# A change to a kernel

A Trainium2 kernel in Tile. Each change is traced through the code before it is run; then its result is given, and at the end why.

## The inputs

From the reference program:

~~~python
D_MODEL = 1024
BATCH = 1
SEQ = 1024
DEPTH = 1
DEC_BATCH = 1
DEC_SEQ = 32
PAST_LEN = 128
CHUNK = 64
N_PAST_CHUNKS = 8
ATT_HEADS = 8
ATT_HEAD_DIM = 64
ATT_WIDTH = ATT_HEADS * ATT_HEAD_DIM
MAX_REL = 256
REL_SIZE = MAX_REL + CHUNK
M_HEADS = 4
M_HEAD_DIM = 128
M_WIDTH = M_HEADS * M_HEAD_DIM
CONV_W = 4
D_FF = -(-8 * D_MODEL // (3 * 256)) * 256
IN_WIDTH = 3 * ATT_WIDTH + 4 * M_WIDTH + 2 * M_HEADS + 2 * D_MODEL
EPS = 1e-6
NEG = -1e30
kernel_name = 'hybrid_stream_bandattn_mlstm_step'
_drawn_inputs = setup_inputs
def setup_inputs(seed: int = 0) -> dict:
    key = jax.random.key(seed)
    ks = jax.random.split(key, 32)
    f32 = jnp.float32
    D = D_MODEL
    def nrm(k, shape, scale):
        return jax.random.normal(k, shape, f32) * scale
    pc = min(N_PAST_CHUNKS * CHUNK, PAST_LEN)
    b_if = jnp.concatenate([
        nrm(ks[14], (DEPTH, M_HEADS), 0.1),
        jnp.linspace(3.0, 6.0, M_HEADS, dtype=f32)[None, :] + nrm(ks[15], (DEPTH, M_HEADS), 0.1),
    ], axis=-1)
    return {
        'x_prompt': nrm(ks[0], (BATCH, SEQ, D), 1.0),
        'x_sample': nrm(ks[1], (DEC_BATCH, DEC_SEQ, D), 1.0),
        'cache_k': nrm(ks[2], (DEPTH, DEC_BATCH, pc, ATT_HEADS, ATT_HEAD_DIM), 1.0),
        'cache_v': nrm(ks[3], (DEPTH, DEC_BATCH, pc, ATT_HEADS, ATT_HEAD_DIM), 1.0),
        'state_conv': nrm(ks[4], (DEPTH, DEC_BATCH, CONV_W - 1, 2 * M_WIDTH), 1.0),
        'state_C': nrm(ks[5], (DEPTH, DEC_BATCH, M_HEADS, M_HEAD_DIM, M_HEAD_DIM), 1.0),
        'state_n': nrm(ks[6], (DEPTH, DEC_BATCH, M_HEADS, M_HEAD_DIM), 1.0),
        'state_m': nrm(ks[7], (DEPTH, DEC_BATCH, M_HEADS), 1.0),
        'c_prompt': nrm(ks[8], (BATCH, D), 1.0),
        'c_sample': nrm(ks[9], (DEC_BATCH, D), 1.0),
        'w_ada': nrm(ks[10], (DEPTH, D, 6 * D), 0.5 * D ** -0.5),
        'b_ada': nrm(ks[11], (DEPTH, 6 * D), 0.02),
        'g_mix': 1.0 + nrm(ks[12], (DEPTH, D), 0.02),
        'w_in': nrm(ks[13], (DEPTH, D, IN_WIDTH), D ** -0.5),
        'b_if': b_if,
        'conv_w': nrm(ks[16], (DEPTH, CONV_W, 2 * M_WIDTH), CONV_W ** -0.5),
        'conv_b': nrm(ks[17], (DEPTH, 2 * M_WIDTH), 0.02),
        'rel_bias': nrm(ks[18], (DEPTH, ATT_HEADS, REL_SIZE), 0.5),
        'mh_gain': 1.0 + nrm(ks[19], (DEPTH, M_WIDTH), 0.02),
        'w_br_att': nrm(ks[20], (DEPTH, ATT_WIDTH, D), ATT_WIDTH ** -0.5),
        'w_br_mlstm': nrm(ks[21], (DEPTH, M_WIDTH, D), M_WIDTH ** -0.5),
        'w_out': nrm(ks[22], (DEPTH, D, D), D ** -0.5),
        'g_ffn': 1.0 + nrm(ks[23], (DEPTH, D), 0.02),
        'w_gate_up': nrm(ks[24], (DEPTH, D, 2 * D_FF), D ** -0.5),
        'w_down': nrm(ks[25], (DEPTH, D_FF, D), D_FF ** -0.5),
        'g_final': 1.0 + nrm(ks[26], (D,), 0.02),
    }
def setup_inputs(seed=0):
    import zlib
    import numpy as np
    out = dict(_drawn_inputs(seed))
    spreads = {}
    factors = {'cache_k': 3.1, 'rel_bias': 4.908, 'mh_gain': 28.668, 'g_ffn': 8.0, 'g_final': 7.47}
    for name, (base, spread) in spreads.items():
        noise = np.random.default_rng([zlib.crc32(name.encode()), seed]).standard_normal(out[name].shape)
        drawn = base * np.exp(spread * noise) if base else spread * noise
        out[name] = jnp.asarray(drawn.astype(out[name].dtype))
    for name, factor in factors.items():
        out[name] = (out[name] * factor).astype(out[name].dtype)
    return out
~~~

## The kernel

This version passes the check below. Parts that the changes do not touch are left out, as marked.

~~~python
from contextlib import ExitStack
import concourse.bass as bass
import concourse.tile as tile
from concourse import mybir
from concourse.masks import make_identity
from concourse._compat import with_exitstack
F32 = mybir.dt.float32
F32R = mybir.dt.float32r
BF16 = mybir.dt.bfloat16
AF = mybir.ActivationFunctionType
ALU = mybir.AluOpType
ENG = mybir.EngineType
PSUM = bass.MemoryType.PSUM
DRAM = bass.MemoryType.DRAM
P = 128
D = 1024
S = 1024
TS = 32
T = S + TS
NT = 352
TILES = [(0, NT), (NT, 2 * NT), (2 * NT, 3 * NT)]
KD = D // P
H = 8
DH = 64
MH = 4
DFF = 2816
NF = DFF // P
EPS = 1e-6
# ... lines 29 to 34 stand in the diff
R_ADA, R_GMIX, R_GFFN, R_GAIN, R_CW, R_CB, R_C = 0, 48, 56, 64, 68, 100, 108
PASSES = ((0, 0), (1, 0), (0, 1))
def col_segments(lo, hi):
    out = []
    if lo < S:
        out.append((0, lo, min(hi, S)))
    if hi > S:
        out.append((1, max(lo, S), hi))
    return out
class Weights:
    def __init__(self):
        self.blocks = []
        self.loaded = self.split_n = self.done = 0
        self.ahead = 2
    def add(self, block):
        self.blocks.append(block)
    def advance(self):
        blocks = self.blocks
        n = len(blocks)
# ... lines 54 to 60 stand in the diff
            elif self.loaded < min(n, self.split_n + 3):
                x = blocks[self.loaded]
                x[3] = x[0]()
                self.loaded += 1
            else:
                return
    def use(self, w):
        self.advance()
        assert any(w is x for x in self.blocks[self.done:self.split_n])
        return w[3]
    def used(self, w):
        w[2] -= 1
class Side:
    def __init__(self):
        self.jobs = []
        self.later = []
    def start(self, gen, steps, ticks, delay=0):
        job = [gen, steps / ticks, -delay * steps / ticks]
        self.jobs.append(job)
        return job
    def step(self, job):
        try:
            next(job[0])
            return True
        except StopIteration:
            self.jobs.remove(job)
            return False
    def tick(self):
        for job in list(self.jobs):
            job[2] += job[1]
            while job[2] >= 1.0 and job in self.jobs:
                job[2] -= 1.0
                self.step(job)
    def drain(self, job):
        while job in self.jobs:
            self.step(job)
    def flush(self, n=1 << 30):
        while self.later and n:
            self.later.pop(0)()
            n -= 1
@with_exitstack
def hybrid_stream_step(
    ctx: ExitStack,
# ... lines 104 to 106 left out
    mh_gain, w_br_att, w_br_mlstm, w_out, g_ffn, w_gate_up, w_down, g_final,
# ... lines 108 to 110 left out
):
    nc = tc.nc
    dbg = dbg or {}
    pe, act, dve, pool, sp = nc.tensor, nc.scalar, nc.vector, nc.gpsimd, nc.sync
    xp, xs_in = x_prompt[0], x_sample[0]
    w_in, w_ada, w_out, w_down = w_in[0], w_ada[0], w_out[0], w_down[0]
    w_bra, w_brm, w_gu = w_br_att[0], w_br_mlstm[0], w_gate_up[0]
    cp = ctx.enter_context(tc.tile_pool(name="const", bufs=1))
    slots = ctx.enter_context(tc.tile_pool(name="slots", bufs=16))
    wraw = ctx.enter_context(tc.tile_pool(name="wraw", bufs=3))
# ... lines 121 to 128 stand in the diff
    def nm(s):
        uid[0] += 1
        return f"{s}_{uid[0]}"
    def slot(shape, dt=F32):
        return slots.tile(shape, dt, tag="s", name=nm("s"))
    def tmpt(shape=(P, T), dt=F32):
        return tmp.tile(list(shape), dt, tag="t", name=nm("t"))
    def mmt():
        return mm.tile([P, 512], F32, tag="mm", name=nm("mm"))
    def ps_s():
        return ps.tile([P, 1024], F32, tag="S", name=nm("psS"))
    def ps_t():
        return ps.tile([P, 1024], F32, tag="PT", name=nm("psT"))
    def ps_v():
        return ps.tile([P, 512], F32, tag="pv", name=nm("psV"))
    def f(ap):
        return ap.bitcast(F32)
    side = Side()
    W = Weights()
# ... lines 148 to 153 left out
    prow = tmpt((P, P))
# ... lines 155 to 164 left out
    for i in range(KD):
        if i % 2 == 0:
            xt = slot([P, 2, D])
# ... lines 168 to 171 left out
    xsm = slot([TS, D])
# ... lines 173 to 179 left out
    def param_cols():
        pt = ps_v()
        pe.transpose(pt[:, :NR], prow[:NR], ident[:NR, :NR])
        dve.tensor_copy(cols, pt[:, :NR])
        act.activation(csil, cols[:, R_C:R_C + 16].rearrange("p (c k) -> p c k", c=2), AF.Silu)
# ... lines 185 to 190 left out
    def bcast_cols(dst, col, widths, base):
        at, i = base, 0
# ... lines 193 to 217 left out
    def square_sum(i):
        n = P if i < 8 else TS
        src = xtok[i] if i < 8 else xsm
# ... lines 221 to 223 left out
        pt = mmt()
# ... lines 225 to 236 left out
        pt = mmt()
# ... lines 238 to 254 left out
    def first_ada():
        for k in range(KD):
# ... lines 257 to 271 left out
            elif k > 1:
                for j in ((0,), (1,), (), (), (2, 3), (4,))[k - 2]:
                    normalised(j)
                if k == 5:
                    W.advance()
    sh1 = cp.tile([P, 2, KD], F32, name="sh1")
    s1 = cp.tile([P, 2, KD], F32, name="s1")
    def first_mod():
        arow = slot([4, 2048])
        act.activation(arow[:, :1024], psA[0][:4], AF.Copy)
        dve.tensor_copy(arow[:, 1024:], psA[1][:4])
        pt = ps_v()
# ... lines 284 to 286 left out
        for i, x in enumerate((sh1, s1)):
            bs = slice(8 * i, 8 * i + 8)
            dve.tensor_tensor(x, p3[:, 0:2, bs], bc2(cols[:, R_ADA + 8 * i:R_ADA + 8 * i + 8]), op=ALU.add)
            dve.tensor_tensor(x, p3[:, 2:4, bs], x, op=ALU.add)
        dve.tensor_scalar(s1, s1, 1.0, None, op0=ALU.add)
        dve.tensor_tensor(s1, s1, bc2(cols[:, R_GMIX:R_GMIX + 8]), op=ALU.mult)
    hs = []
    def first_h(j):
        h = slot([P, 2, T], F32R)
        hp = tmpt()
        for c, a, b in col_segments(0, T):
            act.activation(h[:, 0, a:b], xns[j][:, a:b], AF.Identity, bias=sh1[:, c, j:j + 1],
                           scale=s1[:, c, j:j + 1])
            pool.tensor_scalar(hp[:, a:b], xns[j][:, a:b], s1[:, c, j:j + 1], sh1[:, c, j:j + 1],
                               op0=ALU.mult, op1=ALU.add)
        dve.tensor_tensor(h[:, 1], hp, f(h[:, 0]), op=ALU.subtract)
        hs.append(h)
    def wsplit_tile():
        return wsp.tile([P, 2, 4, P], F32R, tag="wsp", name=nm("wsp"))
    def split_to(dst, src):
        act.activation(dst[:, 0], src, AF.Copy)
        dve.tensor_tensor(dst[:, 1], src, f(dst[:, 0]), op=ALU.subtract)
    def weight(parts, nk, uses=3, home=None):
        def load():
            raw = wraw.tile([P, KD, P], F32, tag="wraw", name=nm("wraw"))
            k = 0
            for src in parts:
                n = src.shape[0] // P
                sp.dma_start(raw[:, k:k + n], src.rearrange("(k p) c -> p k c", p=P))
                k += n
            return raw
        def split(raw):
            if home is slots:
                t = slot([P, 2, KD, P], F32R)
                wt = [t[:, :, :4], t[:, :, 4:]]
            else:
                wt = [wsplit_tile() for _ in range(0, nk, 4)]
            for i, t in enumerate(wt):
# ... lines 325 to 331 stand in the diff
        n = len(xt)
        for k in range(n):
            for q, (a, b) in enumerate(PASSES):
                pe.matmul(pt[:, :hi - lo], wt[(w0 + k) // 4][:, a, (w0 + k) % 4], xt[k][:, b, lo:hi],
                          start=(k == 0 and q == 0), stop=(k == n - 1 and q == 2))
            if k % 2 == 0 and k:
                side.flush(1)
            if k % 2 == 1:
                side.tick()
        if last:
            W.used(w)
        return pt[:, :hi - lo]
    def first_units(w):
        wt = W.use(w)
        pts = [mmt() for _ in TILES]
        for k in range(KD):
# ... lines 348 to 350 left out
            for pt, (lo, hi) in zip(pts, TILES):
                for q, (a, b) in enumerate(PASSES):
                    pe.matmul(pt[:, :hi - lo], wt[k // 4][:, a, k % 4], hs[k][:, b, lo:hi],
                              start=(k == 0 and q == 0), stop=(k == KD - 1 and q == 2))
        for _ in TILES:
            W.used(w)
        return [pt[:, :hi - lo] for pt, (lo, hi) in zip(pts, TILES)]
    gp_cm = tc.tile_pool(name="gates", bufs=1)
    gp = gp_cm.__enter__()
    att_cm = tc.tile_pool(name="att", bufs=2)
    ap_ = att_cm.__enter__()
    ya_d = dr.tile([4, P, T], F32, name="ya_d")
    rb_d = dr.tile([H, P, FLEN], F32, name="rb_d")
    g_d = dr.tile([16, P, T], F32, name="g_d")
    m_d = dr.tile([NC, P], F32, name="m_d")
    def w_cols(c0):
        return weight([w_in[:, c0:c0 + P]], KD)
    plan = []
    att_q, att_k, att_v, vst_t, kf_t, vf_t = {}, {}, {}, {}, {}, {}
    def k_block(hp):
        w = w_cols(KA + hp * P)
        def run():
            kt = att_k[hp] = slot([P, 2, T], F32R)
            kf = ap_.tile([P, T - 512], F32, tag="kf", name=nm("kf"), bufs=1)
            first = first_units(w) if hp == 0 else None
            for t, (lo, hi) in enumerate(TILES):
                pt = first[t] if hp == 0 else unit(w, 0, hs, lo, hi)
                split_to(kt[:, :, lo:hi], pt)
                a = max(lo, 512)
                if a < hi:
                    act.activation(kf[:, a - 512:hi - 512], pt[:, a - lo:], AF.Copy)
            W.advance()
            side.later += [lambda: None, lambda: k_tail(hp, kf), lambda: sample_tail(kf[:, 512:], new_k_s, hp)]
# ... lines 384 to 386 left out
        pt = mmt()
# ... lines 388 to 391 left out
        pt = mmt()
# ... lines 393 to 412 left out
    def split_heads(dst, src, eng=None):
        hi, lo = (dst[:, :, :, 0], dst[:, :, :, 1]) if len(dst.shape) == 5 else (dst[:, :, 0], dst[:, :, 1])
# ... lines 415 to 418 left out
        dve.tensor_tensor(lo, src, f(hi), op=ALU.subtract)
    def v_tail(hp, vf, g):
        if g == 0:
            att_v[hp] = slot([P, KD, 2, 2, DH], F32R)
        pt = mmt()
        for i in range(4):
            c0 = (g * 4 + i) * P
# ... lines 426 to 448 left out
    def gate_block(g, j):
        w = w_cols((GA, GM)[g] + j * P)
        def run():
            raw = tmpt()
# ... lines 453 to 469 left out
        pt = mmt()
# ... lines 471 to 484 left out
    def attention(hp):
# ... lines 486 to 490 left out
        def scores(it):
# ... lines 492 to 499 left out
            if qi < 8:
                n, q0 = P, qi * P
                k0 = max(0, q0 - 512)
                w = q0 + P - k0
                parts = [(0, 0, w)] if w <= 512 else [(0, 0, w // 2), (512, w // 2, w)]
# ... lines 505 to 589 left out
    GT9 = gp.tile([P, NB, 8], F32, name="gates9")
# ... lines 591 to 604 left out
    def mlstm_setup():
# ... lines 606 to 613 left out
        scr = tmpt((24, P))
        sp.dma_start(scr, state_conv[0, 0].rearrange("j (r c) -> (j r) c", c=P))
        pt = mmt()
# ... lines 617 to 619 left out
    def vm_block(pr):
        wd = 256 + (8 if pr == 0 else 0)
        def load():
            raw = slot([P, KD, 264])
            sp.dma_start(raw[:, :, :256],
                         w_in[:, VM + pr * 256:VM + (pr + 1) * 256].rearrange("(k p) c -> p k c", p=P))
            if pr == 0:
                sp.dma_start(raw[:, :, 256:264], w_in[:, GT:GT + 8].rearrange("(k p) c -> p k c", p=P))
            return raw
        def split(raw):
            wh, wl = slot([P, KD, 264], F32R), slot([P, KD, 264], F32R)
# ... lines 631 to 637 stand in the diff
            for i in range(NB):
                whl = W.use(w)
                n = P if i < 8 else TS
                pt = mmt()
                for k in range(KD):
                    for q, (a, b) in enumerate(PASSES):
                        pe.matmul(pt[:n, :wd], hs[k][:, a, i * P:i * P + n], whl[b][:, k, :wd],
                                  start=(k == 0 and q == 0), stop=(k == KD - 1 and q == 2))
                    if k % 2 == 0 and k:
                        side.flush(1)
                    if k % 2 == 1:
                        side.tick()
                W.used(w)
                dst = vp[:, i, :, :P] if i < 8 else vms[:, pr, :, :P]
                act.activation(dst, pt[:n, :256].rearrange("p (h c) -> p h c", h=2), AF.Copy)
                if pr == 0:
                    dve.tensor_tensor(GT9[:n, i], pt[:n, 256:264], bif[:n], op=ALU.add)
            W.advance()
            if pr == 0:
                gate_jobs.append(side.start(gate_math(), 1, 1))
# ... lines 658 to 660 left out
    def gcol(i):
        return gw[:, i].rearrange("p (b h) -> p b h", b=NB)
    def gate_math():
        fx = GT9[:, :, 4:8]
        lf, z, z2, acc, bcs, cs = (gcol(i) for i in range(6))
        dve.scalar_tensor_tensor(z, fx, -1.0, fx, op0=ALU.mult, op1=ALU.max)
# ... lines 667 to 670 left out
        dve.tensor_scalar(z2, z, 2.0, None, op0=ALU.add)
        dve.reciprocal(z2, z2)
        dve.tensor_tensor(z, z, z2, op=ALU.mult)
        yield
        dve.tensor_tensor(z2, z, z, op=ALU.mult)
        dve.tensor_scalar(acc, z2, 1.0 / 17.0, 1.0 / 15.0, op0=ALU.mult, op1=ALU.add)
        for c in (13, 11, 9, 7, 5, 3, 1):
            dve.tensor_tensor(acc, acc, z2, op=ALU.mult)
            dve.tensor_scalar(acc, acc, 1.0 / c, None, op0=ALU.add)
            if c % 4 == 1:
                yield
        dve.tensor_tensor(acc, acc, z, op=ALU.mult)
        dve.tensor_scalar(acc, acc, 2.0, None, op0=ALU.mult)
        dve.scalar_tensor_tensor(lf, fx, 0.0, acc, op0=ALU.min, op1=ALU.subtract)
# ... lines 685 to 691 left out
        pt = mmt()
# ... lines 693 to 703 left out
        pt = mmt()
# ... lines 705 to 715 left out
        pt = mmt()
# ... lines 717 to 735 left out
        pt = mmt()
# ... lines 737 to 754 left out
        pt = mmt()
# ... lines 756 to 795 left out
    def mlstm(pr):
        mp = mp_t[0]
        h0 = 2 * pr
        for job in conv_jobs + gate_jobs:
            side.drain(job)
# ... lines 801 to 809 left out
        def first(i):
# ... lines 811 to 814 left out
            src = m_d[r0:r0 + 2]
# ... lines 816 to 821 left out
            Wt = mp.tile([P, 2, P], F32, tag="W", name=nm("W"), bufs=3)
# ... lines 823 to 836 left out
        def second(i, Wt, kw, n, t0):
# ... lines 838 to 871 left out
            sq = mp.tile([P, P], F32, tag="sq", name=nm("sq"))
# ... lines 873 to 890 left out
        for i in range(NB + 3):
# ... lines 892 to 900 left out
            if i < NB:
                weigh(a[i][0], a[i][1], a[i][3])
            if 0 <= i - 1 < NB:
                _, Wt, kw, n, t0 = a.pop(i - 1)
# ... lines 905 to 907 left out
    ML_STEPS = 2 * (NB + 3)
    amod2 = cp.tile([P, 4, 2, KD], F32, name="amod2")
    gt1, sh2, s2, gt2 = (amod2[:, i] for i in range(4))
    def ada_rest():
        for ch in range(8):
            ac = tmpt((P, 2, 512))
            for k in range(KD):
                wa = gp.tile([P, 512], F32, tag="wa", name=nm("wa"), bufs=2)
                sp.dma_start(wa, w_ada[k * P:(k + 1) * P, 2 * D + ch * 512:2 * D + (ch + 1) * 512])
                for c in range(2):
                    if k == 0:
                        dve.tensor_scalar(ac[:, c], wa, csil[:, c, 0:1], None, op0=ALU.mult)
                    else:
                        dve.scalar_tensor_tensor(ac[:, c], wa, csil[:, c, k:k + 1], ac[:, c],
                                                 op0=ALU.mult, op1=ALU.add)
                    yield
            pt = mmt()
# ... lines 925 to 929 left out
            dve.tensor_tensor(amod2[:, ch // 2, :, (ch % 2) * 4:(ch % 2 + 1) * 4],
                              pt[:, :8].rearrange("p (c k) -> p c k", c=2),
                              cols[:, r0:r0 + 4].unsqueeze(1).to_broadcast([P, 2, 4]), op=ALU.add)
            yield
        dve.tensor_scalar(s2, s2, 1.0, None, op0=ALU.add)
        dve.tensor_tensor(s2, s2, bc2(cols[:, R_GFFN:R_GFFN + KD]), op=ALU.mult)
# ... lines 936 to 938 left out
    def om_block(b):
        w = w_cols(OM + b * P)
        def run():
            if b % 2 == 0:
                om[b // 2] = slot([P, 2, T])
            for lo, hi in TILES:
                pt = unit(w, 0, hs, lo, hi)
                act.activation(om[b // 2][:, b % 2, lo:hi], pt, AF.Copy)
        run.w = w
        return run
    def branch_operands():
        for b in range(4):
            o = om[b // 2][:, b % 2]
            act.activation(o, o, AF.Sigmoid)
# ... lines 953 to 959 stand in the diff
            for h in range(MH):
                sp.dma_start(dbg["ym"][h], om[h // 2][:, h % 2])
        for b in range(4):
# ... lines 963 to 969 stand in the diff
    def chain(*gens):
        for g in gens:
            yield from g
    def b_qkv(hp):
        return [k_block(hp), v_block(hp), q_block(hp)]
    gates = [(g, j) for j in range(KD) for g in range(2)]
    def b_gates(a, b):
        return [gate_block(g, j) for g, j in gates[a:b]]
    def mix(a, b):
        out = []
        for i, x in enumerate(a):
            out.append(x)
            out += b[i * len(b) // len(a):(i + 1) * len(b) // len(a)]
        return out
    def open_mls():
        att_cm.__exit__(None, None, None)
        mls_cm = tc.tile_pool(name="mls", bufs=2)
        mp_t.append(mls_cm.__enter__())
        mp_t.append(mls_cm)
    def conv_rows():
        yield
        pt = mmt()
        pe.transpose(pt[:48, :P], ncv, ident)
        ncr = tmpt((48, P))
# ... lines 994 to 997 left out
    segs = [
# ... lines 999 to 1003 left out
         lambda: attention(3), ATT_STEPS),
        (open_mls, [vm_block(1), conv_block(2), conv_block(6), conv_block(3), conv_block(7)],
         lambda: mlstm(0), ML_STEPS),
        (nothing, [om_block(b) for b in range(4)] + b_gates(6, 16),
         lambda: chain(mlstm(1), conv_rows(), branch_operands()), ML_STEPS + BR_STEPS + 3),
    ]
# ... lines 1010 to 1038 stand in the diff
        sp.dma_start(xres[j], xTs[j])
    for i, (before, blocks, gen, steps) in enumerate(segs):
        before()
        job = None
        if i == 1:
            ada = side.start(ada_rest(), ADA_STEPS, 400)
        if gen is not None:
            ticks = sum(4 * run.w[2] for run in blocks)
            delay = 13 if i >= 5 else 0
            job = side.start(gen(), steps, ticks - delay - 4, delay)
        for run in blocks:
            run()
        if job:
            side.drain(job)
    side.drain(ada)
    side.flush()
    mp_t[1].__exit__(None, None, None)
    gp_cm.__exit__(None, None, None)
    x2p = ctx.enter_context(tc.tile_pool(name="x2p", bufs=1))
    x2 = [x2p.tile([P, T], F32, name=f"x2_{j}") for j in range(KD)]
    merged = []
    for j in range(KD):
        ga, gm = tmpt(), tmpt()
        sp.dma_start(ga, g_d[2 * j])
        sp.dma_start(gm, g_d[2 * j + 1])
        sp.dma_start(x2[j], xres[j])
        mg = slot([P, 2, T], F32R)
        for lo, hi in TILES:
            act.activation(gm[:, lo:hi], gm[:, lo:hi], AF.Sigmoid)
            act.activation(ga[:, lo:hi], ga[:, lo:hi], AF.Sigmoid)
            pm = unit(w_merge[j], 4, ym, lo, hi, False)
            dve.tensor_tensor(gm[:, lo:hi], pm, gm[:, lo:hi], op=ALU.mult)
            pa = unit(w_merge[j], 0, ya, lo, hi)
            dve.tensor_tensor(ga[:, lo:hi], pa, ga[:, lo:hi], op=ALU.mult)
            dve.tensor_tensor(ga[:, lo:hi], ga[:, lo:hi], gm[:, lo:hi], op=ALU.add)
            split_to(mg[:, :, lo:hi], ga[:, lo:hi])
        merged.append(mg)
# ... lines 1076 to 1081 stand in the diff
        pt = ps_v()
        rs = x2p.tile([P, 2, 8], F32, tag="rs", name=nm("rs"), bufs=2)
        dve.memset(rs[:, 0], 1.0)
        for i, (a, b) in enumerate(subs):
            lo = a - a % NT
            sq = sq_last[lo]
            pe.matmul(pt[:b - a, i:i + 1], ss[:, a:b], ones[:, 0:1], start=True, stop=False)
            pe.matmul(pt[:b - a, i:i + 1], sq[:, a - lo:b - lo], ones[:, 0:1], start=False, stop=True)
        for n in sorted({b - a for a, b in subs}):
            for i, (a, b) in enumerate(subs):
                if b - a == n:
                    dve.tensor_scalar(rs[:n, 0, i:i + 1], pt[:n, i:i + 1], 1.0 / D, EPS, op0=ALU.mult, op1=ALU.add)
        pool.tensor_tensor(rs[:, 1], rs[:, 0], mhalf[:, :8], op=ALU.pow)
        yield
        bcast_cols(rb2, rs[:, 1], [b - a for a, b in subs], a0)
        yield
        todo = []
        for lo, hi in tiles:
# ... lines 1100 to 1106 stand in the diff
                                             op0=ALU.mult, op1=ALU.mult)
                    act.activation(h2[j][:, 0, a:b], hv, AF.Identity, bias=sh2[:, c, j:j + 1])
                if todo:
                    low(*todo.pop())
                todo.append((hp, j, lo, hi))
                yield
        low(*todo.pop())
    def low(hp, j, lo, hi):
        for c, a, b in col_segments(lo, hi):
            dve.scalar_tensor_tensor(h2[j][:, 1, a:b], hp[:, a - lo:b - lo], sh2[:, c, j:j + 1],
                                     f(h2[j][:, 0, a:b]), op0=ALU.add, op1=ALU.subtract)
    for pi, tiles in enumerate(parts):
        if pi == 1:
            job = side.start(second_norm(parts[0]), 11, 40)
        for j in range(KD):
            for lo, hi in tiles:
                pt = unit(w_o[pi][j], 0, merged, lo, hi)
                for c, a, b in col_segments(lo, hi):
                    dve.scalar_tensor_tensor(x2[j][:, a:b], pt[:, a - lo:b - lo], gt1[:, c, j:j + 1], x2[j][:, a:b],
                                             op0=ALU.mult, op1=ALU.add)
# ... lines 1127 to 1133 stand in the diff
                    else:
                        sq_last[lo] = sq
        if pi == 1:
            side.drain(job)
# ... lines 1138 to 1145 stand in the diff
            self.st = x2p.tile([P, 4], F32, tag="fst", name=nm("fst"), bufs=4)
            self.y = tmpt((P, D))
            self.parts = 0
        def take(self, j0, j1):
            n = self.b - self.a
            w = self.py[0].shape[1] // P
            for j in range(j0, j1):
                o = (j % w) * P
                pe.transpose(self.py[j // w][:n, o:o + P], x2[j][:, self.a:self.b], ident)
            for c, py in enumerate(self.py):
                lo, hi = max(j0, c * w), min(j1, (c + 1) * w)
                if lo < hi:
                    act.activation(self.y[:n, lo * P:hi * P], py[:n, (lo - c * w) * P:(hi - c * w) * P], AF.Square,
                                   accum_out=self.st[:n, self.parts:self.parts + 1])
                    self.parts += 1
        def scale(self):
            n, st = self.b - self.a, self.st
            for i in range(1, self.parts):
                pool.tensor_tensor(st[:n, 0:1], st[:n, 0:1], st[:n, i:i + 1], op=ALU.add)
            pool.tensor_scalar(st[:n, 0:1], st[:n, 0:1], 1.0 / D, EPS, op0=ALU.mult, op1=ALU.add)
            pool.tensor_tensor(st[:n, 3:4], st[:n, 0:1], mhalf[:n, 0:1], op=ALU.pow)
        def put(self, cuts=1):
            n, y = self.b - self.a, self.y
            out = y_prompt[0, self.a:self.b] if self.a < S else y_sample[0]
            w = self.py[0].shape[1] // (cuts // len(self.py))
            for c in range(cuts):
                cs = slice(c * w, (c + 1) * w)
                py = self.py[c * len(self.py) // cuts]
                o = c * w % py.shape[1]
# ... lines 1175 to 1184 stand in the diff
                last.put()
# ... lines 1186 to 1237 stand in the diff
    for x in ends:
        x.put(2)
_INS = ["x_prompt", "x_sample", "cache_k", "cache_v", "state_conv", "state_C", "state_n", "state_m",
        "c_prompt", "c_sample", "w_ada", "b_ada", "g_mix", "w_in", "b_if", "conv_w", "conv_b", "rel_bias",
        "mh_gain", "w_br_att", "w_br_mlstm", "w_out", "g_ffn", "w_gate_up", "w_down", "g_final"]
_KV = (1, 1, 512, H, DH)
_OUTS = [(1, S, D), (1, TS, D), _KV, _KV, (1, 1, 3, D), (1, 1, MH, P, P), (1, 1, MH, P), (1, 1, MH),
         (1, 1, TS, H, DH), (1, 1, TS, H, DH), (1, 1, 3, D), (1, 1, MH, P, P), (1, 1, MH, P), (1, 1, MH)]
def kernel(**inputs):
# ... lines 1247 to 1253 left out
    for name in _INS:
# ... lines 1255 to 1259 left out
        args.append(nc.dram_tensor(f"in_{name}_dram", a.shape, _mybir.dt.from_np(a.dtype), kind="ExternalInput").ap())
    for i, shape in enumerate(_OUTS):
        args.append(nc.dram_tensor(f"out_{i}_dram", shape, F32, kind="ExternalOutput").ap())
# ... lines 1263 to 1266 left out
~~~

## The check

Each version is built for the chip and then run in the instruction-level simulator with its race detector on. The run must end, and the outputs must be finite and agree with the reference within bounds. A version can fail by a data race, a semaphore race, a deadlock, NaN or inf, wrong values, a read of memory that it has not written, or a refusal by the build. The simulator fills memory that was never written with NaN and refuses most reads of bytes that still belong to an earlier tile. Tile gives a tile its slot at its first write; tiles of one tag take their slots in the order in which the code first writes them, while other ready work may be reordered; a deadlock over slots is found when the kernel is built.

## Change 1, to the kernel above

~~~diff
--- before.py
+++ after.py
@@ -29,6 +29,7 @@
 BIG = 1e30
 WIN = 640
 FLEN = 767
+HALF, QUART = T // 2, T // 4
 NB = 9
 NC = NB * MH
 QA, KA, VA, QM, KM, VM, OM, GT, GA, GM = 0, 512, 1024, 1536, 2048, 2560, 3072, 3584, 3592, 4616
@@ -54,7 +55,8 @@
         while self.done < n and blocks[self.done][2] == 0:
             self.done += 1
         while True:
-            if self.split_n < min(n, self.done + self.ahead) and self.split_n < self.loaded:
+            room = self.split_n < min(n, self.done + self.ahead) and self.split_n < self.loaded - (self.loaded < n)
+            if room and sum(x[4] for x in blocks[self.done:self.split_n + 1]) <= 4:
                 x = blocks[self.split_n]
                 x[3] = x[1](x[3])
                 self.split_n += 1
@@ -121,8 +123,10 @@
     wsp = ctx.enter_context(tc.tile_pool(name="wsp", bufs=4))
     tmp = ctx.enter_context(tc.tile_pool(name="tmp", bufs=4))
     dr = ctx.enter_context(tc.tile_pool(name="scratch", bufs=1, space=DRAM))
-    mm = ctx.enter_context(tc.tile_pool(name="mm", bufs=3, space=PSUM))
-    ps = ctx.enter_context(tc.tile_pool(name="ps", bufs=1, space=PSUM))
+    mm_cm = tc.tile_pool(name="mm", bufs=3, space=PSUM)
+    mm = mm_cm.__enter__()
+    ps_cm = tc.tile_pool(name="ps", bufs=1, space=PSUM)
+    ps = ps_cm.__enter__()
     if "auto" not in dbg:
         ctx.enter_context(tc.manual_schedule(engines={ENG.PE, ENG.Activation, ENG.DVE, ENG.Pool}))
     uid = [0]
@@ -325,7 +329,7 @@
                 n = min(4, nk - 4 * i)
                 split_to(t[:, :, :n], raw[:, 4 * i:4 * i + n])
             return wt
-        return [load, split, uses, None]
+        return [load, split, uses, None, 0 if home is slots else -(-nk // 4)]
     def unit(w, w0, xt, lo, hi, last=True):
         wt = W.use(w)
         pt = mmt()
@@ -631,7 +635,7 @@
             act.activation(wh[:, :, :wd], raw[:, :, :wd], AF.Copy)
             dve.tensor_tensor(wl[:, :, :wd], raw[:, :, :wd], f(wh[:, :, :wd]), op=ALU.subtract)
             return wh, wl
-        w = [load, split, NB, None]
+        w = [load, split, NB, None, 0]
         def run():
             vp = vm[pr] = slot([P, 8, 2, P + 1])
             pool.memset(vp[:, :, :, P:P + 1], 1.0)
@@ -953,7 +957,7 @@
             dve.tensor_tensor(o, o, hm_n[b // 2][:, b % 2], op=ALU.mult)
             y = slot([P, 2, T], F32R)
             yield
-            split_to(y[:, :, 0:T], o)
+            split_to(y, o)
             ym.append(y)
             yield
         if "ym" in dbg:
@@ -963,7 +967,7 @@
             raw = tmpt()
             sp.dma_start(raw, ya_d[b])
             y = slot([P, 2, T], F32R)
-            split_to(y[:, :, 0:T], raw)
+            split_to(y, raw)
             ya.append(y)
             yield
     BR_STEPS = 12
@@ -1010,29 +1014,62 @@
     for _, blocks, _, _ in segs:
         for run in blocks:
             W.add(run.w)
+    class Seven:
+        def __init__(self, fb):
+            self.fb = fb
+            self.s = {}
+            raw = {}
+            def load(c):
+                raw[c] = wraw.tile([P, KD, P], F32, tag="wraw", name=nm("wraw"))
+                c0 = c * DFF + fb * P
+                sp.dma_start(raw[c], w_gu[:, c0:c0 + P].rearrange("(k p) c -> p k c", p=P))
+            def a(i, j):
+                return raw[i][:, 4 * j:4 * j + 4]
+            def sums(*names):
+                if "s3" in names:
+                    self.tiles = tmpt((P, 2, 4, P)), tmpt((P, 2, 4, P))
+                    for i, n in enumerate(("s3", "s2", "s1", "s4")):
+                        self.s[n] = self.tiles[i // 2][:, i % 2]
+                x = self.s
+                for n in names:
+                    u, v, op = {"s1": lambda: (a(1, 0), a(1, 1), ALU.add),
+                                "s2": lambda: (x["s1"], a(0, 0), ALU.subtract),
+                                "s3": lambda: (a(0, 0), a(1, 0), ALU.subtract),
+                                "s4": lambda: (a(0, 1), x["s2"], ALU.subtract)}[n]()
+                    pool.tensor_tensor(x[n], u, v, op=op)
+            def block(src, names=(), ld=lambda: None):
+                def split(_):
+                    sums(*names)
+                    t = wsplit_tile()
+                    split_to(t, src())
+                    return [t]
+                return [ld, split, 1, None, 1]
+            self.blocks = [
+                block(lambda: a(0, 0), ("s3",), lambda: load(0)),
+                block(lambda: self.s["s3"], ("s1", "s2"), lambda: load(1)),
+                block(lambda: a(0, 1)),
+                block(lambda: self.s["s2"], ("s4",)),
+                block(lambda: self.s["s1"]),
+                block(lambda: a(1, 1)),
+                block(lambda: self.s["s4"]),
+            ]
     w_merge = [weight([w_bra[:, j * P:(j + 1) * P], w_brm[:, j * P:(j + 1) * P]], KD) for j in range(KD)]
     parts = [TILES[:1], TILES[1:]]
-    parts_d = [[(0, 396), (396, 792)], [(792, T)]]
     w_o = [[weight([w_out[:, j * P:(j + 1) * P]], KD, len(p)) for j in range(KD)] for p in parts]
-    groups = [range(0, 6), range(6, 12), range(12, 17), range(17, 22)]
-    w_f, w_d = {}, {}
-    for gi, grp in enumerate(groups):
-        for fb in grp:
-            pool_ = slots if fb == 1 else wsp
-            w_f[fb] = (weight([w_gu[:, fb * P:(fb + 1) * P]], KD, 3, pool_),
-                       weight([w_gu[:, DFF + fb * P:DFF + (fb + 1) * P]], KD, 3, pool_))
-        for pi, p in enumerate(parts_d if gi == len(groups) - 1 else [TILES]):
-            for j in range(KD):
-                w_d[gi, pi, j] = weight([w_down[grp[0] * P:(grp[-1] + 1) * P, j * P:(j + 1) * P]], len(grp), len(p))
-    for w in w_merge + w_o[0] + w_o[1]:
+    NPLAIN = 3
+    w_f = [[weight([w_gu[:, c * DFF + fb * P:c * DFF + (fb + 1) * P]], KD, 3, slots if fb == 1 else None)
+            for c in range(2)] for fb in range(NPLAIN)]
+    seven = [Seven(fb) for fb in range(NPLAIN, NF)]
+    parts_d = [(0, HALF), (HALF, HALF + QUART), (HALF + QUART, T)]
+    chunks = [(k, min(k + KD, NF)) for k in range(0, NF, KD)]
+    w_d = [[[weight([w_down[a * P:b * P, j * P:(j + 1) * P]], b - a, 1) for a, b in chunks]
+            for j in range(KD)] for _ in parts_d]
+    for w in w_merge + w_o[0] + w_o[1] + [w for ws in w_f for w in ws] + [w for x in seven for w in x.blocks]:
         W.add(w)
-    for gi, grp in enumerate(groups):
-        for fb in grp:
-            W.add(w_f[fb][0])
-            W.add(w_f[fb][1])
-        for pi in range(2 if gi == len(groups) - 1 else 1):
-            for j in range(KD):
-                W.add(w_d[gi, pi, j])
+    for ws in w_d:
+        for wj in ws:
+            for w in wj:
+                W.add(w)
     first_ada()
     first_mod()
     for j in range(KD):
@@ -1076,6 +1113,8 @@
     ss, rb2 = tmpt(), tmpt()
     sq_last = {}
     h2 = []
+    def half_tile():
+        return x2p.tile([P, HALF], F32, tag="sl", name=nm("sl"), bufs=5)
     def second_norm(tiles):
         a0, a1 = tiles[0][0], tiles[-1][1]
         subs = [(a, min(a + P, hi)) for lo, hi in tiles for a in range(lo, hi, P)]
@@ -1100,7 +1139,7 @@
             for j in range(KD):
                 if len(h2) <= j:
                     h2.append(slot([P, 2, T], F32R))
-                hp = x2p.tile([P, NT], F32, tag="sl", name=nm("hp"), bufs=5)
+                hp = half_tile()
                 for c, a, b in col_segments(lo, hi):
                     hv = hp[:, a - lo:b - lo]
                     dve.scalar_tensor_tensor(hv, x2[j][:, a:b], s2[:, c, j:j + 1], rb2[:, a:b],
@@ -1127,7 +1166,7 @@
                 if j == 0:
                     act.activation(ss[:, lo:hi], x2[j][:, lo:hi], AF.Square)
                 else:
-                    sq = x2p.tile([P, NT], F32, tag="sl", name=nm("sq2"), bufs=5)
+                    sq = half_tile()[:, :NT]
                     act.activation(sq, x2[j][:, lo:hi], AF.Square)
                     if j < KD - 1:
                         pool.tensor_tensor(ss[:, lo:hi], ss[:, lo:hi], sq, op=ALU.add)
@@ -1138,8 +1177,116 @@
     if "x2" in dbg:
         for j in range(KD):
             sp.dma_start(dbg["x2"][j], x2[j])
+    a_d = dr.tile([NF, P, T], F32, name="a_d")
+    TA, TB = [], []
+    def token_sums():
+        for k in range(4):
+            ha, hb = tmpt(), tmpt()
+            for x, j in ((ha, k), (hb, k + 4)):
+                pool.tensor_tensor(x, f(h2[j][:, 0]), f(h2[j][:, 1]), op=ALU.add)
+            yield
+            a1, a2, b1, b2 = ha[:, :HALF], ha[:, HALF:], hb[:, :HALF], hb[:, HALF:]
+            dve.tensor_tensor(a1, a2, a1, op=ALU.subtract)
+            dve.tensor_tensor(a2, b2, a2, op=ALU.subtract)
+            dve.tensor_tensor(b2, b2, a1, op=ALU.subtract)
+            dve.tensor_tensor(b1, b1, b2, op=ALU.subtract)
+            yield
+            for x, lst in ((ha, TA), (hb, TB)):
+                t = slot([P, 2, T], F32R)
+                split_to(t, x)
+                lst.append(t)
+                yield
+    def gate_unit(fb, t):
+        lo, hi = t
+        pg = unit(w_f[fb][0], 0, h2, lo, hi)
+        sl = half_tile()[:, :NT]
+        act.activation(sl, pg, AF.Silu)
+        return sl
+    def up_unit(fb, t, sl, at):
+        lo, hi = t
+        pu = unit(w_f[fb][1], 0, h2, lo, hi)
+        dve.tensor_tensor(at[:, lo:hi], pu, sl, op=ALU.mult)
+    job = side.start(second_norm(parts[1]), 19, 30)
+    W.ahead = 4
+    acts = [tmpt(), tmpt()]
+    for t in TILES:
+        if t is TILES[2]:
+            side.drain(job)
+            job = side.start(token_sums(), 4, 16)
+        for fb in range(2):
+            up_unit(fb, t, gate_unit(fb, t), acts[fb])
+    for fb in range(2):
+        sp.dma_start(a_d[fb], acts[fb])
+    job[1] = 12 / 20
+    for fb in range(2, NPLAIN):
+        at = tmpt()
+        gates_ = [gate_unit(fb, t) for t in TILES]
+        for t, x in zip(TILES, gates_):
+            up_unit(fb, t, x, at)
+        sp.dma_start(a_d[fb], at)
+    side.drain(job)
+    side.flush()
+    ps_cm.__exit__(None, None, None)
+    mm_cm.__exit__(None, None, None)
+    pd = ctx.enter_context(tc.tile_pool(name="psd", bufs=1, space=PSUM))
+    def wide(i):
+        return pd.tile([P, 1024], F32, tag=f"w{i}", name=nm("psw"))
+    def quarters(t):
+        return t.rearrange("p (i c) -> p i c", i=2)[:, :, :QUART]
+    def halved(ap):
+        return ap.rearrange("p (i c) -> p i c", i=2)
+    def product(w, x):
+        wt, = W.use(w)
+        acc = quarters(wide(turn[0] % 4))
+        turn[0] += 1
+        for i in range(2):
+            c = slice(i * QUART, (i + 1) * QUART)
+            for k in range(4):
+                for q, (a, b) in enumerate(PASSES):
+                    pe.matmul(acc[:, i], wt[:, a, k], x[k][:, b, c], start=(k == 0 and q == 0),
+                              stop=(k == 3 and q == 2))
+        W.used(w)
+        return acc
+    turn = [0]
+    B11, B21 = ([h2[k + o][:, :, :HALF] for k in range(4)] for o in (0, 4))
+    B22 = [h2[k + 4][:, :, HALF:] for k in range(4)]
+    T1, T3, T4, T2 = ([t[k][:, :, c] for k in range(4)]
+                      for t in (TA, TB) for c in (slice(0, HALF), slice(HALF, T)))
+    def seven_products(x):
+        p1, g1, u3 = half_tile(), half_tile(), half_tile()
+        at = tmpt()
+        a1, a2 = at[:, :HALF], at[:, HALF:]
+        p1h, g1h, u3h, a1h, a2h = (halved(t) for t in (p1, g1, u3, a1, a2))
+        b = x.blocks
+        m = product(b[0], B11)
+        act.activation(p1h, m, AF.Copy)
+        m7 = product(b[1], T3)
+        m = product(b[2], B21)
+        dve.tensor_tensor(g1h, m, p1h, op=ALU.add)
+        act.activation(g1, g1, AF.Silu)
+        m = product(b[3], T2)
+        dve.tensor_tensor(p1h, m, p1h, op=ALU.add)
+        dve.tensor_tensor(u3h, m7, p1h, op=ALU.add)
+        m = product(b[4], T1)
+        dve.tensor_tensor(a2h, m, u3h, op=ALU.add)
+        dve.tensor_tensor(p1h, m, p1h, op=ALU.add)
+        m = product(b[5], T4)
+        dve.tensor_tensor(a1h, m, u3h, op=ALU.add)
+        dve.tensor_tensor(a1, a1, g1, op=ALU.mult)
+        m = product(b[6], B22)
+        dve.tensor_tensor(p1h, m, p1h, op=ALU.add)
+        act.activation(p1, p1, AF.Silu)
+        dve.tensor_tensor(a2, a2, p1, op=ALU.mult)
+        sp.dma_start(a_d[x.fb], at)
+    for x in seven:
+        seven_products(x)
     gB = tmpt((P, D))
     sp.dma_start(gB, bass.AP(g_final.tensor, g_final.offset, [[0, P], [1, D]]))
+    act_t = []
+    def act_load(k, a, b, o):
+        raw = half_tile()
+        sp.dma_start(raw[:, :b - a], a_d[k][:, a:b])
+        split_to(act_t[k][:, :, o:o + b - a], raw[:, :b - a])
     class Finish:
         def __init__(self, a, b, py):
             self.a, self.b, self.py = a, b, py
@@ -1175,10 +1322,10 @@
                 dve.scalar_tensor_tensor(y[:n, cs], py[:n, o:o + w], self.st[:n, 3:4], gB[:n, cs],
                                          op0=ALU.mult, op1=ALU.mult)
                 sp.dma_start(out[:, cs], y[:n, cs])
-    def finish_some(n):
+    def finish_some(i0, i1):
         last = None
-        for i in range(n):
-            x = Finish(i * P, (i + 1) * P, [ps_s() if i % 2 == 0 else ps_t()])
+        for i in range(i0, i1):
+            x = Finish(i * P, (i + 1) * P, [wide(2 + i % 2)])
             x.take(0, KD)
             x.scale()
             if last:
@@ -1186,52 +1333,55 @@
             last = x
             yield
         last.put()
-    def gate_unit(fb, t):
-        lo, hi = t
-        pg = unit(w_f[fb][0], 0, h2, lo, hi)
-        sl = x2p.tile([P, NT], F32, tag="sl", name=nm("sl"), bufs=5)
-        act.activation(sl, pg, AF.Silu)
-        return sl
-    def up_unit(fb, t, sl, at):
-        lo, hi = t
-        pu = unit(w_f[fb][1], 0, h2, lo, hi)
-        dve.tensor_tensor(sl, pu, sl, op=ALU.mult)
-        split_to(at[:, :, lo:hi], sl)
-    for gi, grp in enumerate(groups):
-        acts = []
-        if gi == 0:
-            job = side.start(second_norm(parts[1]), 19, 30)
-            W.ahead = 4
-            acts = [slot([P, 2, T], F32R) for _ in range(2)]
-            for t in TILES:
-                if t is TILES[2]:
-                    W.ahead = 3
-                for fb in range(2):
-                    up_unit(fb, t, gate_unit(fb, t), acts[fb])
-                if t is TILES[1]:
-                    side.drain(job)
-            W.ahead = 2
-        for fb in grp[len(acts):]:
-            at = slot([P, 2, T], F32R)
-            sl = [gate_unit(fb, t) for t in TILES]
-            for t, x in zip(TILES, sl):
-                up_unit(fb, t, x, at)
-            acts.append(at)
-        last = gi == len(groups) - 1
-        for pi, part in enumerate(parts_d if last else [TILES]):
-            if pi == 1:
-                job = side.start(finish_some(6), 7, 12)
-            for j in range(KD):
-                if pi == 1 and j == KD - 1:
-                    side.drain(job)
-                    ends = [Finish(6 * P, 7 * P, [ps_s()]), Finish(7 * P, S, [ps_t()]), Finish(S, T, [ps_v(), mmt()])]
-                    for x in ends:
-                        x.take(0, j)
-                for lo, hi in part:
-                    pt = unit(w_d[gi, pi, j], 0, acts, lo, hi)
-                    for c, a, b in col_segments(lo, hi):
-                        dve.scalar_tensor_tensor(x2[j][:, a:b], pt[:, a - lo:b - lo], gt2[:, c, j:j + 1],
-                                                 x2[j][:, a:b], op0=ALU.mult, op1=ALU.add)
+    def later_acts():
+        for k in range(NF):
+            act_load(k, *parts_d[2], QUART)
+            yield
+    for k in range(0, NF, 2):
+        t = slot([P, 2, 2, HALF], F32R)
+        act_t += [t[:, 0], t[:, 1]]
+    for k in range(4):
+        act_load(k, 0, HALF, 0)
+    n = 0
+    for pi, (a, b) in enumerate(parts_d):
+        ni = (b - a) // QUART
+        o = QUART if pi == 2 else 0
+        for j in range(KD):
+            if pi == 2 and j == KD - 1:
+                side.drain(job)
+                ends = [Finish(6 * P, 7 * P, [wide(2)]), Finish(7 * P, S, [wide(3)]), Finish(S, T, [wide((n + 1) % 2)])]
+                for x in ends:
+                    x.take(0, j)
+            acc = quarters(wide(n % 2))
+            n += 1
+            for ci, (k0, k1) in enumerate(chunks):
+                wt = W.use(w_d[pi][j][ci])
+                for i in range(ni):
+                    c = slice(o + i * QUART, o + (i + 1) * QUART)
+                    for k in range(k0, k1):
+                        if pi == 0 and j == 0 and i == 0 and k + 4 < NF:
+                            act_load(k + 4, 0, HALF, 0)
+                        for q, (x, y) in enumerate(PASSES):
+                            pe.matmul(acc[:, i], wt[(k - k0) // 4][:, x, (k - k0) % 4], act_t[k][:, y, c],
+                                      start=(k == 0 and q == 0), stop=(k == NF - 1 and q == 2))
+                        if k % 2 == 1:
+                            side.tick()
+                W.used(w_d[pi][j][ci])
+                if pi == 0 and j == KD - 1:
+                    for k in range(k0, k1):
+                        act_load(k, *parts_d[1], 0)
+            for c, u, v in col_segments(a, b):
+                if ni == 2:
+                    dve.scalar_tensor_tensor(halved(x2[j][:, a:b]), acc, gt2[:, 0, j:j + 1], halved(x2[j][:, a:b]),
+                                             op0=ALU.mult, op1=ALU.add)
+                else:
+                    dve.scalar_tensor_tensor(x2[j][:, u:v], acc[:, 0, u - a:v - a], gt2[:, c, j:j + 1], x2[j][:, u:v],
+                                             op0=ALU.mult, op1=ALU.add)
+        if pi == 0:
+            job = side.start(chain(later_acts(), finish_some(0, 4)), NF + 5, 75)
+        elif pi == 1:
+            side.drain(job)
+            job = side.start(finish_some(4, 6), 3, 40)
     for x in ends:
         x.take(KD - 1, KD)
         x.scale()
~~~

### Trace

1. Hunks, in the diff's order.
- `HALF, QUART` = 528, 264.
- `advance`: a split now needs one further block loaded and a sum of `x[4]` of at most 4.
- The PSUM pools `mm` and `ps` become closable.
- `weight` and `vm_block` gain a fifth field.
- `split_to(y, o)` and `split_to(y, raw)` use whole tiles.
- `Seven`: two `tmp` tiles, two `wraw` tiles and seven `wsp` tiles for each fb.
- `w_f`, `seven` and `w_d` are listed anew.
- `half_tile`: tag "sl", 528 wide, 5 bufs.
- `token_sums`: `tmp` pairs into eight slots.
- New gate/up section, with `acts` and `at` now in `tmp`.
- `product` and `seven_products` over the PSUM pool `psd`.
- `Finish` on `wide`, and a new down projection from `a_d`.

2. Is the listing order sound for `advance`? `Seven` block 0 computes s3 = `a(0, 0)` - `a(1, 0)`, and `raw[1]` is loaded by block 1. The new term `self.loaded - (self.loaded < n)` forces block 1 to be loaded before block 0 is split. The load comes first in program order, so there is no KeyError and no unwritten read.

3. wsp has 4 bufs. A plain weight of 8 k-blocks counts 2, a `Seven` block 1, and fb 1 lives in slots and counts 0. The cap of 4 matches the ring. In the TILES loop all four of w_f[0] and w_f[1] must be split at once: 2+2+0+0 = 4, with `W.ahead = 4`. The assertion in `use` holds.

4. Algebra of the seven products. `token_sums` gives a1 = B12-B11 (T1), a2 = B22-B12 (T3), b2 = B22-T1 (T2) and b1 = B21-T2 (T4 negated). The unpacking (TA first, TA second, TB first, TB second) = T1, T3, T4, T2 agrees. Outputs: g1 = P1+P2; p1 = P1+P6; u3 = p1+P7; a2 = u3+P5; a1 = u3+A22(B21-T2); last p1 = P1+P6+P5+S4·B22. These are the four Winograd quadrants, so the values are right.

5. PSUM: `wide` is 1024 fp32, two banks. Four tags make 8 banks, once both old pools are closed. `quarters` puts column 0 of each half at 0 and 512, 264 wide, so each matmul stays inside one bank. Each group has its own start flag in its own bank. Legal.

6. Space: "sl" grows by 5 × 176 × 4 = 3520 bytes. `tmp` tiles of [2,4,128] are 4096 bytes, under 4224. Slot tiles [2,2,528] are 8448 bytes, the same as [2,T]. The total cannot be formed from the printed lines.

7. Now the `tmp` ring: `bufs=4`. Does it carry its new users? Before the gate/up section `ss` and `rb2` hold two. `acts[0]` and `acts[1]` are written after the first up units, making four. `side.drain(job)` at TILES[2] ends `second_norm`, so ss and rb2 are free when `token_sums` first writes ha and hb. Four again, so it closes so far. Whether the unseen part of `bcast_cols` takes a tmp tile is left out; it would run near ticks 3 to 4, before acts is written.

8. Pace of `token_sums`. Each k has four yields: pool adds; DVE subtracts; split of ha; split of hb. Rate 4/16 over four units of 4 ticks gives exactly 4 calls in TILES[2], so k = 0 is complete. Then `job[1] = 12 / 20`, and fb 2 has 3 gate units (ticks 1-12) and 3 up units (ticks 13-24). After t ticks about 0.6·t calls have run.

9. At tick 12: 7 calls, 11 in total. The last one is the split of ha for k = 2, and hb of k = 2 still waits. At the first `up_unit`, `W.use(w_f[2][1])` calls `advance`. w_f[2][0] has no uses left, so `done` moves to w_f[2][1]. Sums: with b0, 2+1 = 3; with b1, 4; with b2, 5, refused. So b0 and b1 of Seven(3) are split here. During the gate units 2+2+1 = 5 barred it.

10. Those splits write s3 into `self.tiles[0]` and s1 into `self.tiles[1]`, then s2 into tiles[0]. Two tmp buffers are taken. They stay needed: s2 is read by the b3 split, s1 by b4, s4 by b6, all after w_f[2][1] is done. Holders now: tiles[0], tiles[1] and hb of k = 2. The fourth buffer comes from acts, whose DMAs have been issued and depend on nothing ahead.

11. Inside the first up unit, ticks 13 to 16: floor(0.6·14) = 8, so the twelfth call splits hb of k = 2. floor(0.6·15) = 9 (at tick 16 at the latest if rounding falls short), so the thirteenth call writes ha and hb of k = 3 by `pool.tensor_tensor`. Holders: tiles[0], tiles[1], ha, hb. All four buffers are full.

12. After the unit's matmuls comes `dve.tensor_tensor(at[:, lo:hi], pu, sl, op=ALU.mult)`, the first write of `at`. `at = tmpt()` stands before the gates, but does the call reserve a buffer? No, the slot is given at the first write, so `at` is fifth in line for four buffers.

13. Can any holder leave without DVE going on? ha is next read by `dve.tensor_tensor(a1, a2, a1, ...)` in the fourteenth call, at tick 17 of the next up unit, behind the `at` write on the same engine. hb waits likewise. tiles[0] and tiles[1] need splits whose `dve.tensor_tensor(dst[:, 1], ...)` also stand later. `manual_schedule` names DVE among its engines, so traced order is the order there. The `at` write waits for a release that lies behind it: a cycle.

14. Could the adds of k = 3 fall after the `at` write and spare it? That would need fewer than 9 calls by tick 16, but 0.6·16 = 9.6. Were ha and hb split already? That takes tick 20. The cycle therefore depends on no timing.

15. The remaining places. In steady `seven_products`, a Seven's tiles are last read by its b6 split at `use(b[3])`, before the next Seven's s3 is written at `use(b[4])`. Two tiles plus two `at` fit. h2, TA and TB together hold 16 slots, as many as exist; w_f[1]'s two are free by then. The 11 act_t slots need those released, which the matmuls of the last Seven's products do.

16. Weighing: algebra, banks, weight order and wsp counts close. The tmp ring does not: at the first up unit of fb 2, two Seven sum tiles and the ha/hb of k = 3 fill it while DVE's next instruction needs a fifth. This is met on every schedule, and a slot deadlock is found at build. The forecast is a deadlock, before any value is computed.

Verdict before the run: it deadlocks (chance of passing: 7 in 100).

### Result

The version deadlocked.

~~~text
DeadlockException: Deadlock detected!
Tile wraw_1468_10681 (needed by I-10682, InstDMACopy from kernel.py::1025) is waiting for a slot of tag 'wraw' of pool 'wraw' (bufs=3); all of that tag's slots are held by wraw_1383_9922, wraw_1422_10293, wraw_1465_10651.
Tile t_1431_10392 (needed by I-10542, InstTensorTensor from kernel.py::1208) is waiting for a slot of tag 't' of pool 'tmp' (bufs=4); all of that tag's slots are held by t_1445_10499, t_1446_10500, t_1451_10538, t_1452_10539.
If the tiles on a line above must be live at the same time, raise bufs= for their tag or give some of them another tag.
  line 1413, in kernel: with _tile.TileContext(nc) as tc:
~~~

## Trying a fix

Steps 9 to 13 found this: `t_1431_10392` is fb 2's `at`; `t_1445_10499` and `t_1446_10500` are the sum tiles, `t_1451_10538` and `t_1452_10539` k = 3's `ha` and `hb`. The `wraw` line follows. `job[1] = 12 / 20` set it off; k = 3 must finish before the up units.

~~~diff
--- before.py
+++ after.py
@@ -1218,5 +1218,5 @@
     for fb in range(2):
         sp.dma_start(a_d[fb], acts[fb])
-    job[1] = 12 / 20
+    job[1] = 1.0
     for fb in range(2, NPLAIN):
         at = tmpt()
~~~

Four calls ran in `TILES[2]`; one per tick over the twelve gate ticks makes sixteen, so the last `hb` is split before Seven(3)'s sums and `at` are written. Then three `tmp` tiles are live. The `TA` and `TB` slots total 16 with `h2`, fb 1's being released earlier. Later rings recount clean. The SBUF total and the rounding of the seven-product sums against the bounds remain unproven, so a pass is likely but not sure. Chance of passing: 77 in 100.

The patched version passed the check.

The run confirms the repair in the simulator; the patched version was not run on a chip. The patch cures the fault and gives up only the overlap of `token_sums` with the up units of fb 2. "k = 3 must finish before the up units" asks too much: one split of the k = 3 pair ahead of the first write of `at` would free a buffer. The pass also lifts the forecast's doubt on space and rounding for this check.

## Why change 1 failed

A tag's first writes need a free buffer in traced order, and no release that they wait for may stand behind them on the same engine or depend on work that waits for them. The rule comes from slot assignment at the first write and from DVE being in `manual_schedule`. Before the change, the `acts` and `at` tiles lay in `slots`, and neither `token_sums` nor sum tiles took `tmp`, so this section could not fill the ring.

On a chip. The build stops while the instructions are being ordered, so no program exists and nothing reaches a chip.

The trace in hindsight. The forecast was right, and steps 9 to 13 decided it. Counting `nm` calls from `t_1431` bears out their order: six for three gate units and seven for calls 5 to 11 put the sum tiles at 1445 and 1446; two `wsp`, one `mm` and one slot tile follow, then 1451 and 1452. Step 10 does not support "The fourth buffer comes from acts": it leaves out ha of k = 2, first written before the sum tiles and split by the eleventh call. The buffers of `acts`, of the k = 0 and k = 1 pairs and of this ha can all be released by earlier work, and the printed lines do not say which buffer goes to which tile. Step 7's remark on `bcast_cols` rests on left-out lines. The deadlock does not depend on either. The patched version's pass settles the space doubt of step 6.

To carry over. When background jobs and look-ahead splits share a tag with the main path, list every holder at each first write in traced order, using the tick rate, and check that no release that the write needs stands behind it on the same engine, where `manual_schedule` names that engine, or depends on work that waits for it.
